# SBUF layout: 32-byte gaps between the split-operand buffers, and a new home for the attention page-weight buffer

A Trainium2 kernel in raw Bass, reviewed for correctness before it was run.

## The reference

~~~python
import math, functools
import jax, jax.numpy as jnp
from jax import lax
import numpy as np
D_MODEL = 1024
BATCH = 1
SEQ = 512
DEPTH = 2
DEC_BATCH = 8
DEC_SEQ = 8
PAST_LEN = 256
PAGE_SIZE = 128
N_A = DEPTH // 2
N_B = DEPTH - N_A
D_FF = ((8 * D_MODEL // 3 + 127) // 128) * 128
P_DIM = 256
H_A = 8
DK = 128
DV = 128
QKV_DIM = H_A * (2 * DK + DV)
PROJ_A = QKV_DIM + H_A * DV + 2 * H_A
CONV_W = 4
CHUNK = 64
H_B = 16
HD_B = D_MODEL // H_B
Q_BLOCK = 128
SB_BIAS_INIT = -8.0
EPS = 1e-6
kernel_name = "yoco_gdn_stickbreaking_macaron_step"
def _rms_norm(x, g):
    xf = x.astype(jnp.float32)
    y = xf * lax.rsqrt(jnp.mean(xf * xf, axis=-1, keepdims=True) + EPS)
    return (y * g.astype(jnp.float32)).astype(x.dtype)
def _l2norm(x):
    return x * lax.rsqrt(jnp.sum(x * x, axis=-1, keepdims=True) + EPS)
def _swiglu(h, w_in, w_out):
    gu = h @ w_in
    gate, up = gu[..., :D_FF], gu[..., D_FF:]
    return (jax.nn.silu(gate) * up) @ w_out
def _gated_delta_chunked(q, k, v, g, beta, s0):
    f32 = jnp.float32
    bsz, t_len, h, dk = q.shape
    dv = v.shape[-1]
    c = min(CHUNK, t_len)
    pad = (-t_len) % c
    q = _l2norm(q.astype(f32)) * (dk ** -0.5)
    k = _l2norm(k.astype(f32))
    v = v.astype(f32)
    g = g.astype(f32)
    beta = beta.astype(f32)
    if pad:
        pw = ((0, 0), (0, pad), (0, 0), (0, 0))
        q, k, v = jnp.pad(q, pw), jnp.pad(k, pw), jnp.pad(v, pw)
        g, beta = jnp.pad(g, pw[:3]), jnp.pad(beta, pw[:3])
    n = (t_len + pad) // c
    def blk(t):
        return jnp.moveaxis(t.reshape((bsz, n, c, h) + t.shape[3:]), 3, 1)
    q, k, v, g, beta = blk(q), blk(k), blk(v), blk(g), blk(beta)
    gc = jnp.cumsum(g, axis=-1)
    incl = jnp.tril(jnp.ones((c, c), dtype=bool))
    strict = jnp.tril(jnp.ones((c, c), dtype=bool), -1)
    diff = gc[..., :, None] - gc[..., None, :]
    decay = jnp.where(incl, jnp.exp(jnp.where(incl, diff, 0.0)), 0.0)
    kb = k * beta[..., None]
    m = jnp.where(strict, jnp.einsum('bhnid,bhnjd->bhnij', kb, k) * decay, 0.0)
    eye = jnp.eye(c, dtype=f32)
    rhs = jnp.concatenate([v * beta[..., None], kb * jnp.exp(gc)[..., None]], axis=-1)
    sol = lax.linalg.triangular_solve(eye + m, rhs, left_side=True, lower=True,
                                      unit_diagonal=True)
    u, w = sol[..., :dv], sol[..., dv:]
    qk = jnp.where(incl, jnp.einsum('bhnid,bhnjd->bhnij', q, k) * decay, 0.0)
    q_dec = q * jnp.exp(gc)[..., None]
    k_dec = k * jnp.exp(gc[..., -1:] - gc)[..., None]
    g_tot = jnp.exp(gc[..., -1])
    def step(s, xs):
        u_n, w_n, qk_n, qd_n, kd_n, gt_n = xs
        v_new = u_n - jnp.einsum('bhck,bhkv->bhcv', w_n, s)
        o_n = (jnp.einsum('bhck,bhkv->bhcv', qd_n, s)
               + jnp.einsum('bhcs,bhsv->bhcv', qk_n, v_new))
        s = s * gt_n[..., None, None] + jnp.einsum('bhck,bhcv->bhkv', kd_n, v_new)
        return s, o_n
    xs = tuple(jnp.moveaxis(t, 2, 0) for t in (u, w, qk, q_dec, k_dec, g_tot))
    s_fin, o = lax.scan(step, s0.astype(f32), xs)
    o = jnp.moveaxis(jnp.moveaxis(o, 0, 2), 1, 3).reshape(bsz, n * c, h, dv)[:, :t_len]
    return o, s_fin
def _gdn_mixer(h, conv_prev, s0, w_in, w_conv, a_log, dt_bias, o_norm, w_out):
    bsz, t_len, _ = h.shape
    proj = h @ w_in
    qkv = proj[..., :QKV_DIM]
    gate = proj[..., QKV_DIM:QKV_DIM + H_A * DV]
    a_in = proj[..., QKV_DIM + H_A * DV:QKV_DIM + H_A * DV + H_A]
    b_in = proj[..., QKV_DIM + H_A * DV + H_A:]
    xp = jnp.concatenate([conv_prev.astype(qkv.dtype), qkv], axis=1)
    conv = xp[:, 0:t_len] * w_conv[0]
    for j in range(1, CONV_W):
        conv = conv + xp[:, j:j + t_len] * w_conv[j]
    conv = jax.nn.silu(conv)
    new_conv = xp[:, t_len:]
    q = conv[..., :H_A * DK].reshape(bsz, t_len, H_A, DK)
    k = conv[..., H_A * DK:2 * H_A * DK].reshape(bsz, t_len, H_A, DK)
    v = conv[..., 2 * H_A * DK:].reshape(bsz, t_len, H_A, DV)
    beta = jax.nn.sigmoid(b_in.astype(jnp.float32))
    g = -jnp.exp(a_log.astype(jnp.float32)) * jax.nn.softplus(
        a_in.astype(jnp.float32) + dt_bias.astype(jnp.float32))
    o, s_new = _gated_delta_chunked(q, k, v, g, beta, s0)
    o = _rms_norm(o.astype(h.dtype), o_norm) * jax.nn.silu(gate.reshape(bsz, t_len, H_A, DV))
    return o.reshape(bsz, t_len, H_A * DV) @ w_out, new_conv, s_new.astype(h.dtype)
def _stick_breaking(q, k, v, bias, q_start):
    f32 = jnp.float32
    t_q = q.shape[1]
    qb = min(Q_BLOCK, t_q)
    scale = HD_B ** -0.5
    bias_f = bias.astype(f32)[None, :, None, None]
    outs = []
    for s0 in range(0, t_q, qb):
        s1 = min(s0 + qb, t_q)
        n_keys = q_start + s1
        kb, vb = k[:, :n_keys], v[:, :n_keys]
        z = jnp.einsum('bqhd,bkhd->bhqk', q[:, s0:s1].astype(f32), kb.astype(f32)) * scale + bias_f
        q_pos = q_start + s0 + jnp.arange(s1 - s0)
        k_pos = jnp.arange(n_keys)
        mask = k_pos[None, :] < q_pos[:, None]
        log_keep = jnp.where(mask, jax.nn.log_sigmoid(-z), 0.0)
        after = lax.cumsum(log_keep, axis=3, reverse=True) - log_keep
        att = jnp.where(mask, jnp.exp(jax.nn.log_sigmoid(z) + after), 0.0)
        outs.append(jnp.einsum('bhqk,bkhd->bqhd', att.astype(v.dtype), vb))
    return jnp.concatenate(outs, axis=1)
def _sb_mixer(h, k_all, v_all, q_start, w_q, bias, w_o):
    bsz, t_len, _ = h.shape
    q = (h @ w_q).reshape(bsz, t_len, H_B, HD_B)
    o = _stick_breaking(q, k_all, v_all, bias, q_start)
    return o.reshape(bsz, t_len, H_B * HD_B) @ w_o
def _trunk(x, p, conv0, rec0, k_past, v_past, w):
    bsz, t_len, _ = x.shape
    q_start = 0 if k_past is None else k_past.shape[1]
    convs, recs = [], []
    k_all = v_all = k_new = v_new = None
    for i in range(DEPTH):
        x = x + 0.5 * _swiglu(_rms_norm(x, w['ffn1_norm'][i]), w['ffn1_w_in'][i], w['ffn1_w_out'][i])
        h = _rms_norm(x, w['mix_norm'][i])
        if i < N_A:
            y, c_new, s_new = _gdn_mixer(h, conv0[i], rec0[i], w['a_w_in'][i], w['a_conv'][i],
                                         w['a_A_log'][i], w['a_dt_bias'][i], w['a_o_norm'][i],
                                         w['a_w_out'][i])
            convs.append(c_new)
            recs.append(s_new)
        else:
            y = _sb_mixer(h, k_all, v_all, q_start, w['b_w_q'][i - N_A], w['b_bias'][i - N_A],
                          w['b_w_o'][i - N_A])
        x = x + y
        x = x + 0.5 * _swiglu(_rms_norm(x, w['ffn2_norm'][i]), w['ffn2_w_in'][i], w['ffn2_w_out'][i])
        x = x + (p[i] @ w['ple_w_in'][i]) * jax.nn.sigmoid(
            _rms_norm(x, w['ple_norm'][i]) @ w['ple_w_gate'][i])
        if i == N_A - 1:
            kv = _rms_norm(x, w['kv_norm']) @ w['w_kv']
            k_new = kv[..., :H_B * HD_B].reshape(bsz, t_len, H_B, HD_B)
            v_new = kv[..., H_B * HD_B:].reshape(bsz, t_len, H_B, HD_B)
            if k_past is None:
                k_all, v_all = k_new, v_new
            else:
                k_all = jnp.concatenate([k_past.astype(k_new.dtype), k_new], axis=1)
                v_all = jnp.concatenate([v_past.astype(v_new.dtype), v_new], axis=1)
    y = _rms_norm(x, w['final_norm'])
    return y, jnp.stack(convs), jnp.stack(recs), k_new, v_new
def setup_inputs(seed: int = 0) -> dict:
    key = jax.random.key(seed)
    keys = iter(jax.random.split(key, 48))
    f32 = jnp.float32
    def nrm(shape, scale=1.0):
        return jax.random.normal(next(keys), shape, f32) * scale
    def gain(shape):
        return 1.0 + 0.02 * jax.random.normal(next(keys), shape, f32)
    n_pages = PAST_LEN // PAGE_SIZE
    n_used = DEC_BATCH * n_pages
    n_phys = n_used + max(1, n_used // 4)
    page_table = jax.random.permutation(next(keys), n_phys)[:n_used].reshape(
        DEC_BATCH, n_pages).astype(jnp.int32)
    dt = jax.random.uniform(next(keys), (N_A, H_A), f32, minval=0.001, maxval=0.1)
    return {
        'x_prompt': nrm((BATCH, SEQ, D_MODEL)),
        'x_sample': nrm((DEC_BATCH, DEC_SEQ, D_MODEL)),
        'cache_k': nrm((n_phys, PAGE_SIZE, H_B, HD_B)),
        'cache_v': nrm((n_phys, PAGE_SIZE, H_B, HD_B)),
        'state_conv': nrm((N_A, DEC_BATCH, CONV_W - 1, QKV_DIM)),
        'state_rec': nrm((N_A, DEC_BATCH, H_A, DK, DV), 0.1),
        'page_table': page_table,
        'p_prompt': nrm((DEPTH, BATCH, SEQ, P_DIM)),
        'p_sample': nrm((DEPTH, DEC_BATCH, DEC_SEQ, P_DIM)),
        'ffn1_norm': gain((DEPTH, D_MODEL)),
        'ffn1_w_in': nrm((DEPTH, D_MODEL, 2 * D_FF), D_MODEL ** -0.5),
        'ffn1_w_out': nrm((DEPTH, D_FF, D_MODEL), D_FF ** -0.5),
        'mix_norm': gain((DEPTH, D_MODEL)),
        'ffn2_norm': gain((DEPTH, D_MODEL)),
        'ffn2_w_in': nrm((DEPTH, D_MODEL, 2 * D_FF), D_MODEL ** -0.5),
        'ffn2_w_out': nrm((DEPTH, D_FF, D_MODEL), D_FF ** -0.5),
        'ple_w_in': nrm((DEPTH, P_DIM, D_MODEL), P_DIM ** -0.5),
        'ple_norm': gain((DEPTH, D_MODEL)),
        'ple_w_gate': nrm((DEPTH, D_MODEL, D_MODEL), D_MODEL ** -0.5),
        'a_w_in': nrm((N_A, D_MODEL, PROJ_A), D_MODEL ** -0.5),
        'a_conv': nrm((N_A, CONV_W, QKV_DIM), CONV_W ** -0.5),
        'a_A_log': jnp.log(jax.random.uniform(next(keys), (N_A, H_A), f32, minval=1.0, maxval=16.0)),
        'a_dt_bias': dt + jnp.log(-jnp.expm1(-dt)),
        'a_o_norm': gain((N_A, DV)),
        'a_w_out': nrm((N_A, H_A * DV, D_MODEL), (H_A * DV) ** -0.5),
        'kv_norm': gain((D_MODEL,)),
        'w_kv': nrm((D_MODEL, 2 * H_B * HD_B), D_MODEL ** -0.5),
        'b_w_q': nrm((N_B, D_MODEL, H_B * HD_B), D_MODEL ** -0.5),
        'b_bias': SB_BIAS_INIT + 0.5 * jax.random.normal(next(keys), (N_B, H_B), f32),
        'b_w_o': nrm((N_B, H_B * HD_B, D_MODEL), (H_B * HD_B) ** -0.5),
        'final_norm': gain((D_MODEL,)),
    }
def reference(x_prompt, x_sample, cache_k, cache_v, state_conv, state_rec, page_table,
              p_prompt, p_sample, ffn1_norm, ffn1_w_in, ffn1_w_out, mix_norm, ffn2_norm,
              ffn2_w_in, ffn2_w_out, ple_w_in, ple_norm, ple_w_gate, a_w_in, a_conv, a_A_log,
              a_dt_bias, a_o_norm, a_w_out, kv_norm, w_kv, b_w_q, b_bias, b_w_o, final_norm):
    w = dict(ffn1_norm=ffn1_norm, ffn1_w_in=ffn1_w_in, ffn1_w_out=ffn1_w_out,
             mix_norm=mix_norm, ffn2_norm=ffn2_norm, ffn2_w_in=ffn2_w_in,
             ffn2_w_out=ffn2_w_out, ple_w_in=ple_w_in, ple_norm=ple_norm,
             ple_w_gate=ple_w_gate, a_w_in=a_w_in, a_conv=a_conv, a_A_log=a_A_log,
             a_dt_bias=a_dt_bias, a_o_norm=a_o_norm, a_w_out=a_w_out, kv_norm=kv_norm,
             w_kv=w_kv, b_w_q=b_w_q, b_bias=b_bias, b_w_o=b_w_o, final_norm=final_norm)
    bp = x_prompt.shape[0]
    conv0_p = [jnp.zeros((bp, CONV_W - 1, QKV_DIM), x_prompt.dtype) for _ in range(N_A)]
    rec0_p = [jnp.zeros((bp, H_A, DK, DV), x_prompt.dtype) for _ in range(N_A)]
    y_prompt, conv_prompt, rec_prompt, k_prompt, v_prompt = _trunk(
        x_prompt, p_prompt, conv0_p, rec0_p, None, None, w)
    db, n_pages = page_table.shape
    k_past = cache_k[page_table].reshape(db, n_pages * cache_k.shape[1], H_B, HD_B)
    v_past = cache_v[page_table].reshape(db, n_pages * cache_v.shape[1], H_B, HD_B)
    conv0_s = [state_conv[i] for i in range(N_A)]
    rec0_s = [state_rec[i] for i in range(N_A)]
    y_sample, conv_sample, rec_sample, k_sample, v_sample = _trunk(
        x_sample, p_sample, conv0_s, rec0_s, k_past, v_past, w)
    return (y_prompt, y_sample, conv_prompt, rec_prompt, k_prompt, v_prompt,
            conv_sample, rec_sample, k_sample, v_sample)
_drawn_inputs = setup_inputs
def setup_inputs(seed=0):
    import zlib
    import numpy as np
    out = dict(_drawn_inputs(seed))
    spreads = {}
    factors = {'cache_k': 6.458,
     'cache_v': 5.067,
     'ffn1_norm': 4.573,
     'ffn2_norm': 6.459,
     'ple_norm': 200.0,
     'a_o_norm': 5.499,
     'kv_norm': 7.838,
     'b_w_q': 5.923,
     'b_bias': 8.0,
     'b_w_o': 3.625,
     'final_norm': 21.015}
    for name, (base, spread) in spreads.items():
        noise = np.random.default_rng([zlib.crc32(name.encode()), seed]).standard_normal(out[name].shape)
        drawn = base * np.exp(spread * noise) if base else spread * noise
        out[name] = __import__('jax').numpy.asarray(drawn.astype(out[name].dtype))
    for name, factor in factors.items():
        out[name] = (out[name] * factor).astype(out[name].dtype)
    return out
~~~

## The kernel before

This version passed the check below.

Parts that the change does not touch are left out, as marked.

~~~python
from contextlib import ExitStack
import concourse.bass as bass
from concourse import mybir
F32 = mybir.dt.float32
F32R = mybir.dt.float32r
I32 = mybir.dt.int32
ALU = mybir.AluOpType
ACT = mybir.ActivationFunctionType
ds = bass.ds
P = 128
NEG_BIG = -1.0e30
SOFTPLUS_CAP = 40.0
EPS = 1e-6
SLOT = 2048
class Step:
    def __init__(self, kind, stats=False, after=None, sums=False, fills=(), layer=0, units=0, ka=0, kb=0, loads=None,
                 view=None, rhs=None, dst=None, scale=1.0, coef=1.0):
        self.kind = kind
        self.stats = stats
        self.after = after
        self.sums = sums
        self.fills = fills
# ... lines 23 to 28 left out
def program(nc, A, O):
    _, TP, D = A["x_prompt"].shape
    NB, TD, _ = A["x_sample"].shape
    TS = NB * TD
    T = TP + TS
    HC = T // 2
    C0 = 320
    KD = D // P
    FF = A["ffn1_w_in"].shape[2] // 2
    FT = FF // P
    PK = A["p_prompt"].shape[-1] // P
    QKV = A["a_conv"].shape[-1]
    CT = QKV // P
    HA = A["a_A_log"].shape[-1]
    CW = A["a_conv"].shape[1]
    CP = CW - 1
    DH = P
    PROJ = A["a_w_in"].shape[-1]
    HB = A["b_bias"].shape[-1]
    HD = D // HB
    PT = TP // P
    NT = PT + 1
    NPG = A["page_table"].shape[1]
    NPHYS, PGS = A["cache_k"].shape[:2]
    assert (T, HC, KD, HA, CW, PK, NPG, HD, PGS, TS) == (576, 288, 8, 8, 4, 2, 2, 64, 128, 64) and CT == 3 * HA
    XP = CP + TP + NB * (CP + TD)
    XC = XP - CP
    GROUPS = [(0, KD), (KD, KD), (2 * KD, FT - 2 * KD)]
    AB0 = PROJ - P
    RB = 96
    NR = P - RB
    RA = NR - 2 * HA
    ctx = ExitStack()
    with ctx:
        base = (nc.sbuf_base + 31) // 32 * 32
        room = (nc.sbuf_usable_end - 64 - base) // 32 * 32
        def size(shape):
            n = 4
            for s in shape[1:]:
                n *= s
            return (n + 31) // 32 * 32
        class Region:
            def __init__(self, start, end):
                self.at, self.end = start, end
            def take(self, name, shape, dt=F32):
                t = nc.alloc_sbuf_tensor_at(name, shape, dt, offset=base + self.at)
                self.at += size(shape)
                assert self.at <= self.end, (name, self.at, self.end)
                return t
        def sem(name):
            return ctx.enter_context(nc.semaphore(name))
        whole = Region(0, room)
        xT = whole.take("xT", [P, KD, T])
        w_hi = whole.take("w_hi", [P, 2, KD, P], F32R)
        w_lo = whole.take("w_lo", [P, 2, KD, P], F32R)
        raw = whole.take("raw", [P, 2, SLOT])
        p_hi = whole.take("p_hi", [P, PK, T], F32R)
        p_lo = whole.take("p_lo", [P, PK, T], F32R)
        norm0 = whole.at
        rs = whole.take("rs", [P, T])
        ssum = whole.take("ssum", [P, T])
        std = whole.take("std", [P, T])
        norm1 = whole.at
        ident = whole.take("ident", [P, P])
        ones = whole.take("ones", [P, P])
        triu = whole.take("triu", [P, P])
        tril = whole.take("tril", [P, P])
        ident_r = whole.take("ident_r", [P, P], F32R)
        future = whole.take("future", [P, P], F32R)
        same = whole.take("same", [TS, TS])
        triu_s = whole.take("triu_s", [TS, TS])
        lt_s = whole.take("lt_s", [TS, TS])
        neg_lt_s = whole.take("neg_lt_s", [TS, TS])
        eps = whole.take("eps", [P, 1])
        gain = whole.take("gain", [P, 10 * KD + 1])
        bias_b = whole.take("bias_b", [P, HB])
        pages = whole.take("pages", [1, NB * NPG], I32)
        scratch0 = whole.at
        gate_s = whole.take("gate_s", [P, T])
        up_s = whole.take("up_s", [P, T])
        gate_f = whole.take("gate_f", [P, T])
        hid_f = whole.take("hid_f", [P, T])
        sqb = whole.take("sqb", [P, 2, T])
        hx0 = whole.at
        hx_hi = whole.take("hx_hi", [P, KD, T], F32R)
        hx_lo = whole.take("hx_lo", [P, KD, T], F32R)
        hx1 = whole.at
        hid_hi = whole.take("hid_hi", [P, KD, T], F32R)
        hid_lo = whole.take("hid_lo", [P, KD, T], F32R)
        tail0 = whole.at
        r = Region(hx1, tail0)
        x_rows = r.take("x_rows", [P, NT, D])
        gain_rows = r.take("gain_rows", [10 * KD + 1, P])
        r = Region(hx1, room)
        qkv = r.take("qkv", [P, CT, T])
        gates = r.take("gates", [P, HA, T])
        small0 = r.at
        lm = r.take("lm", [P, 7, P])
        conv_w = r.take("conv_w", [P, CW, CT])
        neg_le = r.take("neg_le", [P, P])
        neg_le_s = r.take("neg_le_s", [TS, TS])
        a_col = r.take("a_col", [P, 1])
        ea_col = r.take("ea_col", [P, 1])
        dt_col = r.take("dt_col", [P, 1])
        e32 = r.take("e32", [P, 32])
        hot = r.take("hot", [P, 31])
        small1 = r.at
        xpad = r.take("xpad", [P, 2, XP])
        old_T = r.take("old_T", [P, CT, NB * CP])
        r = Region(scratch0, hx0)
        cv = r.take("cv", [P, 2, XP])
        new_T = r.take("new_T", [P, CT, CP + NB * CP])
        r = Region(hx0, hx1)
        new_rows = r.take("new_rows", [CP + NB * CP, QKV])
        r = Region(tail0, room)
        kT = r.take("kT", [P, KD, T])
        v_tok = r.take("v_tok", [P, NT, D])
        tail1 = r.at
        p_f, p_rows = [], []
        for layer, r in enumerate((Region(tail0, small0), Region(tail1, room))):
            p_f.append(r.take(f"p_f{layer}", [P, PK, T]))
            p_rows.append(r.take(f"p_rows{layer}", [P, NT, PK * P]))
            if layer == 0:
                conv_rows = r.take("conv_rows", [CW * CT, P])
                old_rows = r.take("old_rows", [NB * CP, QKV])
        vT = Region(hx1, tail0).take("vT", [P, KD, T])
        tok_out = Region(hx1 + KD * size([P, T]), tail0).take("tok_out", [P, 2, D])
        r = Region(hx0, tail0)
        yT = r.take("yT", [P, KD, T])
        r = Region(hx1, tail0)
        qT = r.take("qT", [P, KD, T])
        pin = Region(hx1, tail0).take("pin", [P, KD, T])
        r = Region(small1, room)
        ab = r.take("ab", [P, T])
        after_ab = r.at
        ps = ctx.enter_context(nc.psum_tensor("ps", [P, 8, 512], F32))
        flat = ps[:].rearrange("p b n -> p (b n)")
        PARTS = ((0, C0), (C0, T))
        TILE = tuple(flat[:, 1024 * m + 512 - C0:1024 * m + 512 - C0 + T] for m in range(2))
        HALF = ps[:, 0:2, 0:HC]
        STAT = ps[:, 4:6, 0:HC]
        def halves(ap):
            return ap.rearrange("p (c n) -> p c n", c=2)
        def seqs(ap, n=TD):
            return ap.rearrange("p (b t) -> p b t", t=n)
        raw_in = [sem("raw_in0"), sem("raw_in1")]
        w_hi_done = sem("w_hi_done")
        w_lo_done = sem("w_lo_done")
        tile_done = sem("tile_done")
        evac = [sem("evac_a"), sem("evac_b")]
        silu_done = sem("silu_done")
        hid_mul = sem("hid_mul")
        hid_hi_done = sem("hid_hi_done")
        hid_done = sem("hid_done")
        hx_hi_done = sem("hx_hi_done")
        hx_done = sem("hx_done")
        ple_mul = sem("ple_mul")
        x_add = sem("x_add")
        sq_done = sem("sq_done")
        ssum_zero = sem("ssum_zero")
        ssum_done = sem("ssum_done")
        stat_done = sem("stat_done")
        std_done = sem("std_done")
        rs_done = sem("rs_done")
        const_zero = sem("const_zero")
        const_done = sem("const_done")
        x_in = sem("x_in")
        gain_in = sem("gain_in")
        small_in = sem("small_in")
        col_in = sem("col_in")
        old_in = sem("old_in")
        p_in = sem("p_in")
        setup_tr = sem("setup_tr")
        setup_ev = sem("setup_ev")
        p_tr = sem("p_tr")
        p_ev = sem("p_ev")
        p_hi_done = sem("p_hi_done")
        p_done = sem("p_done")
        y_done = sem("y_done")
        stored = sem("stored")
        pad_ready = sem("pad_ready")
        tap_done = sem("tap_done")
        conv_step = sem("conv_step")
        conv_done = sem("conv_done")
        new_done = sem("new_done")
        tok_tr = sem("tok_tr")
        tok_ev = [sem("tok_ev_vector"), sem("tok_ev_scalar")]
        tok_stored = [sem("tok_stored0"), sem("tok_stored1")]
        def pair_loads(w, col0, k0=0, k=KD):
            wv = w.rearrange("(k p) n -> p k n", p=P)
            half = k // 2
            def view(slot):
                return slot[:, 0:k * 2 * P].rearrange("p (k n) -> p k n", n=2 * P)
# ... lines 222 to 234 left out
        EARLY_FILLS = 10
        SETUP_FILLS = 13
# ... lines 237 to 239 left out
        HX, HID, PR = (hx_hi, hx_lo), (hid_hi, hid_lo), (p_hi, p_lo)
# ... lines 241 to 255 left out
        def ple(layer, after):
            product("pin", KD // 2, PK, PK, pair_loads(A["ple_w_in"][layer], 0, 0, PK), PR)
            product("ple", KD // 2, KD, KD, pair_loads(A["ple_w_gate"][layer], 0), HX, stats=True, after=after, sums=True)
        def rows_of(src, dst):
            out = []
            for i in range(NT):
                n = P if i < PT else TS
                for half in range(2):
                    to = (tok_out[0:n, i % 2] if dst is None else dst[0:n, i])[:, half * D // 2:(half + 1) * D // 2]
                    out.append(([src[:, KD // 2 * half + q, i * P:i * P + n] for q in range(KD // 2)], to, i))
            return out
# ... lines 267 to 279 left out
        product("lin", KD // 2, KD, KD, pair_loads(A["w_kv"], 0), HX, stats=True, dst=kT, scale=1.0)
        product("lin", KD // 2, KD, KD, pair_loads(A["w_kv"], D), HX, dst=vT, scale=1.0)
        stage("kvout", after=FFN1 + KD, fills=rows_of(kT, None) + rows_of(vT, v_tok))
        ffn("ffn1", 1, MIX + KD, stats=False, between=("p",))
        product("lin", KD // 2, KD, KD, pair_loads(A["b_w_q"][0], 0), HX, stats=True, dst=qT, scale=HD ** -0.5)
# ... lines 285 to 395 left out
        LEVELS = 7
        S_LEVELS = 3
# ... lines 398 to 411 left out
                eng.wait_ge(*order[name])
        steps("gdn_tensor", "tok_ab gc_all bc_s kk_s qk_s vt_s kt_s xtr_s am1_s dm1_s dtm1_s am2_s dtm2_s wm_s ut_s "
                            "sw_s vtr_s om_s " + " ".join(f"su{h}_s" for h in range(HA)))
        steps("gdn_vector", "z sp g tokc0 tokc1 rec rows_gc rows_gcs rows_be rows_bes cst0 cst1 rlo0 rlo32 rlo64 kdx0 kdx1 be0 be1 "
                            "mq_s mk_s mg_s mb_s qn_s kn_s kb_s qd_s dsub_s dneg_s mt_s qkm_s vb_s kbg_s kd_s gts_s "
                            "mo0_s xt0_s mo1_s xu1_s xtu1_s mo2_s xtu2_s vnt_s os_s vnc_s osum_s "
                            + "vnm0_s " + " ".join(f"vnm{h}_s upd{h - 1}_s" for h in range(1, HA)) + f" upd{HA - 1}_s orec ilo")
        steps("gdn_scalar", "ea e l sg std16 rhi0 rhi32 rhi64 ex0 ex1 exk0 exk1 eb_s dexp_s xc_s acp1_s acp2_s wn_s utc_s ostd ihi e32r")
        steps("gdn_pool", " ".join(f"stg{h}_s" for h in range(HA)))
        g = {n: sem("gdn_" + n) for n in (
            "square", "summed", "sel", "bc", "qn", "kn", "kb", "dsub", "eb", "dexp", "qd", "vcopy", "kk", "qk", "vt", "kt",
            "mt", "qkm", "vb", "kbg", "kd", "mo", "xtr", "xc", "am", "acp", "dm", "dtm", "xu", "xtu", "wm", "wn",
            "vm", "vcp", "om", "ocp", "sm", "su", "osq", "osum", "bco", "of", "og")}
        prompt_state_out = sem("prompt_state_out")
        sample_states_in = sem("sample_states_in")
        sample_states_out = sem("sample_states_out")
        r = Region(small1, room)
        r.at = after_ab
        rows = r.take("rows", [P, T])
        over_sg = Region(r.at, r.at + size([P, T]))
        sg = r.take("sg", [P, T])
        tokc = r.take("tokc", [P, NT, 2 * NR])
        sel = r.take("sel", [P, 2, 2, P], F32R)
        cst = r.take("cst", [P, 2 * PT * HA + 2 * HA])
        est = r.take("est", [P, 2 * PT * HA + 2 * HA])
        bec = r.take("bec", [P, NT * HA])
        kdc = r.take("kdc", [P, NT * HA])
        state = over_sg.take("state", [P, 2, DH])
        gts = over_sg.take("gts", [P, HA * NB])
        e32_r = over_sg.take("e32_r", [P, HA], F32R)
        r = Region(norm0, norm1)
        rows_hi = r.take("rows_hi", [P, TP], F32R)
        rows_lo = r.take("rows_lo", [P, TP], F32R)
        C_G, C_B = RA, NR + RA + HA
        C_E, C_S = PT * HA, 2 * PT * HA
        r = Region(scratch0, hx1)
        z_buf, e_buf, l_buf, std16 = (r.take(n, [P, T]) for n in ("z_buf", "e_buf", "l_buf", "std16"))
        sqk = r.take("sqk", [P, 2, T])
        r = Region(scratch0, hx1)
        names = ("knT", "kbT", "qnT", "qdT", "dx", "mt", "x", "xt", "vb", "kbg", "kd", "qkm")
        lane = [{n: r.take(f"{n}{a}", [P, PT, P]) for n in names} for a in range(2)]
        for a in range(2):
            lane[a]["vn"] = r.take(f"vn{a}", [P, P])
            lane[a]["A"], lane[a]["mo"], lane[a]["wn"], lane[a]["eb"], lane[a]["vc"] = (
                lane[a][n] for n in ("kbT", "dx", "x", "mt", "x"))
        r = Region(scratch0, hx1)
        vnm = [r.at]
        kn_s, kb_s = r.take("kn_s", [P, HA, TS]), r.take("kb_s", [P, HA, TS])
        vnm.append(r.at)
        qn_s, eb_s = r.take("qn_s", [P, HA, TS]), r.take("eb_s", [P, HA, TS])
        vnm = [Region(v, r.at).take(f"vnm{n}", [TS, NB, DH]) for n, v in enumerate(vnm)]
        wq_s = r.take("wq_s", [P, HA * NB, 2 * TD])
        dx_s, mt_s, x_s, xt_s, qkm_s = (r.take(n, [P, HA, TS]) for n in ("dx_s", "mt_s", "x_s", "xt_s", "qkm_s"))
        vb_s, kbg_s, kd_s = (r.take(n, [TS, HA, DH]) for n in ("vb_s", "kbg_s", "kd_s"))
        vnT_s, oT_s = (r.take(n, [P, HA, TS]) for n in ("vnT_s", "oT_s"))
        A_s, mo_s, vn_s = eb_s, dx_s, kbg_s
        r = Region(scratch0, hx0)
        ostd = r.take("ostd", [P, T])
        osq = Region(r.at, hx0).take("osq", [P, 2, T])
        inv_hi = r.take("inv_hi", [P, T], F32R)
        inv_lo = r.take("inv_lo", [P, T], F32R)
        r = Region(hx1 + 2 * HA * size([P, T]), small0)
        of = r.take("of", [P, 4, T])
        og = r.take("og", [P, 4, T])
        def st(h):
            return qkv[:, HA + 2 * h:HA + 2 * h + 2, 0:TP].rearrange("p c (b d) -> p c b d", d=DH)
        def st1(h, b):
            return qkv[:, HA + 2 * h + b // PT, (b % PT) * DH:(b % PT + 1) * DH]
        def bank(n, k=1):
            return ps[:, n] if k == 1 else ps[:, n:n + k].rearrange("p b n -> p (b n)")
        def by_head(ap):
            return ap.rearrange("p (h t) -> p h t", h=HA)
        def cnt(hp, a, per_head, n):
            return hp * (2 * per_head) + (2 * n + a + 1)
        def dyn(ap, at):
            return ap[:, ds(at, 1)].squeeze(1)
        def gdn_sp(sp, s):
            with sp.Fori(0, HA // 2) as hp:
                for a in range(2):
                    sp.wait_ge(g["su"], cnt(hp, a, PT, PT - 1))
                    sp.dma_start(O["rec_prompt"][0, 0][ds(hp * 2 + a, 1)].squeeze(0), state[:, a]).then_inc(prompt_state_out, 16)
            sp.wait_ge(g["vt"], HA)
            sp.wait_ge(g["kn"], HA)
            for h in range(HA):
                src = A["state_rec"][0].rearrange("b h k v -> h k b v")[h]
                for c in range(2):
                    sp.dma_start(st(h)[:, c], src[:, c * PT:(c + 1) * PT]).then_inc(sample_states_in, 16)
            for h in range(HA):
                after(sp, f"upd{h}_s")
                dst = O["rec_sample"][0].rearrange("b h k v -> h k b v")[h]
                for c in range(2):
                    sp.dma_start(dst[:, c * PT:(c + 1) * PT], st(h)[:, c]).then_inc(sample_states_out, 16)
        def gdn_pool(pool, s):
            def mask(hp, a, level):
                L = lane[a]
                if level == 0:
                    pool.wait_ge(g["mt"], hp * 2 + (a + 1))
                    pool.wait_ge(g["qkm"], hp * 2 + (a + 1))
                elif level == 1:
                    pool.wait_ge(g["xtu"], cnt(hp, a, LEVELS, 0))
                else:
                    pool.wait_ge(g["am"], cnt(hp, a, LEVELS - 1, level - 2))
                nc.gpsimd.tensor_tensor(L["mo"][:], L["mt"][:], lm[:, level].unsqueeze(1).to_broadcast((P, PT, P)),
                                        ALU.mult).then_inc(g["mo"], 1)
            pool.wait_ge(tile_done, 2 * s.n["unit"])
            with pool.Fori(0, HA // 2) as hp:
                for a in range(2):
                    for n in range(2):
                        nc.gpsimd.tensor_copy(sel[:, a, n], e32[:, ds(hp * 2 + (a + n * HA), 1)].to_broadcast((P, P))
                                              ).then_inc(g["sel"], 1)
                for level in range(LEVELS):
                    for a in range(2):
                        mask(hp, a, level)
            for h in range(HA):
                pool.wait_ge(sample_states_in, 32 * HA)
                after(pool, "sw_s", "gts_s")
                gt = gts[:, h * NB:(h + 1) * NB].rearrange("p (c b) -> p c b", c=2).unsqueeze(3).to_broadcast((P, 2, PT, DH))
                done(f"stg{h}_s", nc.gpsimd.tensor_tensor(st(h), st(h), gt, ALU.mult))
            for h in range(HA):
                pool.wait_ge(g["of"], h + 1)
                if h >= 4:
                    pool.wait_ge(hid_done, s.n["hid"] + h - 3)
                nc.gpsimd.tensor_tensor(og[:, h % 4], of[:, h % 4], gates[:, h], ALU.mult).then_inc(g["og"], 1)
        def gdn_act(act, s):
            R = slice(RB, P)
# ... lines 537 to 564 left out
            with act.Fori(0, HA // 2) as hp:
                for a in range(2):
                    L = lane[a]
# ... lines 568 to 570 left out
                for a in range(2):
                    L = lane[a]
# ... lines 573 to 619 left out
        def gdn_dve(dve, s):
            R = slice(RB, P)
# ... lines 622 to 656 left out
            with dve.Fori(0, HA // 2) as hp:
# ... lines 658 to 689 left out
                for level in range(LEVELS):
                    for a in range(2):
                        L = lane[a]
# ... lines 693 to 712 left out
            S = slice(0, TS)
# ... lines 714 to 796 left out
        def gdn_pe(pe, s):
# ... lines 798 to 828 left out
            with pe.Fori(0, HA // 2) as hp:
# ... lines 830 to 862 left out
                for level in range(1, LEVELS):
                    for a in range(2):
                        L = lane[a]
# ... lines 866 to 874 left out
                    for a in range(2):
                        L = lane[a]
# ... lines 877 to 887 left out
                for a in range(2):
                    L = lane[a]
# ... lines 890 to 894 left out
                for i in range(PT):
                    for a in range(2):
                        L = lane[a]
# ... lines 898 to 906 left out
                    for a in range(2):
                        L = lane[a]
# ... lines 909 to 936 left out
                after(pe, f"acp{level}_s", f"xtu{level - 1}_s" if level > 1 else "xt0_s", "mt_s", "qkm_s")
                if level < S_LEVELS - 1:
                    heads(f"dm{level}_s", 4, lambda h: xt_s[0:TS, h], lambda h: A_s[0:TS, h])
                heads(f"dtm{level}_s", 5, lambda h: A_s[0:TS, h], lambda h: xt_s[0:TS, h])
            after(pe, f"xtu{S_LEVELS - 1}_s", "kbg_s", "vb_s", "kd_s")
            heads("wm_s", 2, lambda h: kbg_s[:, h], lambda h: xt_s[0:TS, h], rows_=P)
            heads("ut_s", 3, lambda h: vb_s[:, h], lambda h: xt_s[0:TS, h], rows_=P)
            after(pe, "wn_s", "qd_s")
            pe.wait_ge(sample_states_in, 32 * HA)
            sw = bank(6, 2).rearrange("p (x t) -> p x t", t=2 * TD)
            for h in range(HA):
                for b in range(NB):
                    last = mm(sw[:, h * NB + b], st1(h, b), wq_s[:, h * NB + b], start=True, stop=True)
            done("sw_s", last)
            after(pe, "vnt_s")
            heads("vtr_s", 0, lambda h: vnT_s[:, h], None, w=DH, transposed=True)
            after(pe, "vnc_s")
            heads("om_s", 2, lambda h: vn_s[:, h], lambda h: qkm_s[0:TS, h], rows_=P)
            after(pe, "os_s", f"xtu{S_LEVELS - 1}_s")
            for h in range(HA):
                after(pe, f"vnm{h}_s")
                if h >= 2:
                    after(pe, f"upd{h - 2}_s")
                for half in range(2):
                    last = mm(bank(4 + 2 * (h % 2) + half), kd_s[:, h], vnm[h % 2][:, half * PT:(half + 1) * PT].rearrange("p b d -> p (b d)"),
                              start=True, stop=True)
                done(f"su{h}_s", last)
            after(pe, "vnc_s")
            for h in range(HA):
                pe.wait_ge(g["osq"], h + 1)
                for half in range(2):
                    last = mm(HALF[0:HA, half], hot[:, 15 - h:15 - h + HA], osq[:, h % 2, half * HC:(half + 1) * HC],
                              start=h == 0, stop=h == HA - 1)
                last.then_inc(g["osum"], 1)
            after(pe, "ostd", f"upd{HA - 1}_s", "ilo", "e32r")
            for h in range(HA):
                if h >= 4:
                    pe.wait_ge(g["of"], h - 3)
                for half in range(2):
                    row_h = e32_r[0:HA, h:h + 1].to_broadcast((HA, P))
                    mm(norm_bank(h)[:, half], row_h, inv_hi[0:HA, half * HC:(half + 1) * HC], start=True, stop=False)
                    last = mm(norm_bank(h)[:, half], row_h, inv_lo[0:HA, half * HC:(half + 1) * HC], start=False, stop=True)
                last.then_inc(g["bco"], 1)
            pe.wait_ge(g["of"], HA)
        NP = HB // 2
        HS = 2 * TS
        PGC = HB * TD
        ZW = 5 * 512
        at = {n: sem("at_" + n) for n in (
            "zero", "q_sample", "minus", "new_out", "k_tr", "z_page", "zb_page", "zc_page", "e_page", "l_page", "max_page",
            "r_page", "sub_page", "att_page", "o_page", "o_sum", "o_hi_page", "o_lo_page",
            "c_first", "z", "zc", "e", "l", "max", "r", "att", "o_head")}
        k_page_in = sem("k_page_in")
        v_page_in = sem("v_page_in")
        k_ev = [sem("k_ev_scalar"), sem("k_ev_vector")]
        r = Region(hx0, hx1)
        q_blocks = r.take("q_blocks", [P, NP, 2, NB, TD])
        ls = r.take("ls", [P, 2, ZW])
        att = r.take("att", [P, ZW])
        minus_tril = r.take("minus_tril", [P, P])
        minus_ones = r.take("minus_ones", [P, P])
        r = Region(scratch0, hx0)
        k_page = [r.take(f"k_page{n}", [P, D]) for n in range(NPG)]
        v_page = [r.take("v_page0", [P, D])]
        o_sum = r.take("o_sum", [P, NP, TD])
        r = Region(tail1, room)
        v_page.append(r.take("v_page1", [P, D]))
        zb_page = r.take("zb_page", [P, NPG, PGC])
        ls_page = r.take("ls_page", [P, NPG, PGC])
        zb_new = Region(r.at, room).take("zb_new", [TS, HB, TS])
        kT_page = r.take("kT_page", [P, NPG, NP, P])
        r = Region(norm0, norm1)
        ls_new = r.take("ls_new", [TS, HB, TS])
        o_new = r.take("o_new", [P, NP, NB, TD])
        steps("at_tensor", "zn rn on")
        steps("at_vector", "zbn zcn maxn keepn maskn subn")
        steps("at_scalar", "en ln attn")
        scores = ps[:, 0:5].rearrange("p b n -> p (b n)")
        O_BANK, K_BANK, PAGE_BANK = 5, 6, 7
        BANK_A, BANK_B, BANK_C = (0, 1024), (512, 1536), 2048
        QC = TP // 2
        def keys(t, a, b):
            first = (BANK_A[a], BANK_B[a], BANK_C + a * QC, BANK_B[a] + TP - P)[b]
            return t[:, first:first + TP - b * P]
        def bank_of(t, first):
            return t[:, first:first + 512]
        def bias_of(n, a):
            return bias_b[:, 2 * n + a:2 * n + a + 1]
        def attend_sp(sp, s):
            sp.wait_ge(small_in, 32)
            sp.wait_ge(ssum_done, KD * s.n["sum"])
            sp.wait_ge(hid_done, s.n["hid"])
            sp.wait_ge(p_done, 2 * PK)
            for b in range(NB):
                number = [sp.value_load(pages[0:1, n:n + 1], min_val=0, max_val=NPHYS - 1) for n in range(b * NPG, (b + 1) * NPG)]
                if b:
                    sp.wait_ge(at["k_tr"], 4 * b)
                for n in range(NPG):
                    sp.dma_start(k_page[n][:], A["cache_k"][ds(number[n], 1)].squeeze(0).rearrange("s h d -> s (h d)")
                                 ).then_inc(k_page_in, 16)
                if b:
                    sp.wait_ge(at["o_page"], b)
                for n in range(NPG):
                    sp.dma_start(v_page[n][:], A["cache_v"][ds(number[n], 1)].squeeze(0).rearrange("s h d -> s (h d)")
                                 ).then_inc(v_page_in, 16)
        def attend_pool(pool, s):
            pool.wait_ge(small_in, 32)
            pool.wait_ge(tile_done, 2 * s.n["unit"])
            nc.gpsimd.memset(q_blocks[:], 0.0).then_inc(at["zero"], 1)
            nc.gpsimd.tensor_scalar(minus_tril[:], tril[:], -1.0, 0.0, ALU.mult, ALU.add).then_inc(at["minus"], 1)
            nc.gpsimd.memset(minus_ones[:], -1.0).then_inc(at["minus"], 1)
            pool.wait_ge(at["zero"], 1)
            pool.wait_ge(at["minus"], 2)
            for m in range(2):
                pool.wait_ge(evac[m], s.n["unit"] if m == 0 else s.n["eb"])
            for a in range(2):
                rows_ = slice(a * HD, (a + 1) * HD)
                nc.gpsimd.tensor_copy(q_blocks[rows_, :, a].rearrange("p f b t -> p f (b t)"), qT[rows_, :, TP:T]
                                      ).then_inc(at["q_sample"], 1)
            pool.wait_ge(at["o_lo_page"], 2 * NB)
        def attend_act(act, s):
            nc.scalar.preload_act_table_set("natural_log_exp_and_others")
            def exps(n, banks, g):
                for first in banks:
                    g += 1
                    part = bank_of(ls[:, n % 2], first)
                    act.wait_ge(at["zc"], 5 * n + g)
                    nc.scalar.activation(part, part, ACT.Exp).then_inc(at["e"], 1)
            def lns(n, banks, g):
# ... lines 1066 to 1078 left out
            def page_weights(n):
                act.wait_ge(at["sub_page"], n + 1)
                nc.scalar.activation(zb_page[:], zb_page[:], ACT.Exp).then_inc(at["att_page"], 1)
            def page_output(n):
                act.wait_ge(at["o_sum"], n + 1)
# ... lines 1084 to 1130 left out
        def attend_dve(dve, s):
# ... lines 1132 to 1155 left out
            def page_sub(n):
                dve.wait_ge(at["r_page"], n + 1)
                tt(zb_page[:], zb_page[:], ps[:, PAGE_BANK, NPG * PGC:].rearrange("p (n x) -> p n x", n=NPG), ALU.subtract
                   ).then_inc(at["sub_page"], 1)
            def page_output(n):
                dve.wait_ge(at["o_page"], n + 1)
                for a in range(2):
                    rows_ = slice(a * HD, (a + 1) * HD)
                    last = tt(o_sum[rows_], ps[rows_, PAGE_BANK, 0:PGC].rearrange("p (f h t) -> p f h t", h=2, t=TD)[:, :, a],
                              o_new[rows_, :, n], ALU.add)
                last.then_inc(at["o_sum"], 1)
# ... lines 1167 to 1188 left out
            for n in range(NP):
# ... lines 1190 to 1214 left out
                dve.wait_ge(at["z_page"], n + 1)
                for pg in range(NPG):
                    last = tt(zb_page[:, pg].rearrange("p (h t) -> p h t", t=TD),
                              ps[:, PAGE_BANK, pg * PGC:(pg + 1) * PGC].rearrange("p (h t) -> p h t", t=TD), lowered(bias_b[:], TD), ALU.add)
                last.then_inc(at["zb_page"], 1)
                dve.wait_ge(at["zb_page"], n + 1)
                nc.vector.tensor_scalar(ls_page[:], zb_page[:], SOFTPLUS_CAP, None, ALU.min).then_inc(at["zc_page"], 1)
                dve.wait_ge(at["l_page"], n + 1)
                tt(ls_page[:], ls_page[:], zb_page[:], ALU.max).then_inc(at["max_page"], 1)
            page_sub(NP - 1)
            page_output(NP - 1)
            page_output_lo(NP - 1)
        def attend_pe(pe, s):
# ... lines 1228 to 1256 left out
            def page_scores(n):
                for m in range(2):
                    pe.wait_ge(k_ev[m], 2 * n + 2)
                pe.wait_ge(at["o_sum"], n)
                for pg in range(NPG):
                    for f in range(NP):
                        c0 = (pg * NP + f) * 2 * TD
# ... lines 1264 to 1266 left out
            def page_sums(n):
                pe.wait_ge(at["max_page"], n + 1)
                r_out = ps[:, PAGE_BANK, NPG * PGC:]
                mm(r_out, tril[:], ls_page[:].rearrange("p n x -> p (n x)"), start=True, stop=False, skip_group_check=True)
                mm(r_out[:, 0:PGC], ones[:], ls_page[:, 1], start=False, stop=False, skip_group_check=True)
                newer = ls_new[:].rearrange("p h (b t) -> p h b t", t=TD)[:, :, n]
                for pg in range(NPG):
                    last = mm(r_out[:, pg * PGC:(pg + 1) * PGC].rearrange("p (h t) -> p h t", t=TD), ones[0:TS], newer,
                              start=False, stop=pg == NPG - 1, skip_group_check=True)
                last.then_inc(at["r_page"], 1)
            def page_outputs(n):
                pe.wait_ge(v_page_in, 32 * (n + 1))
                pe.wait_ge(at["att_page"], n + 1)
                for pg in range(NPG):
                    for f in range(NP):
                        c = slice(f * 2 * TD, (f + 1) * 2 * TD)
                        last = mm(ps[:, PAGE_BANK, c], v_page[pg][:, f * P:(f + 1) * P], zb_page[:, pg, c],
                                  start=pg == 0 and f == 0, stop=pg == NPG - 1, skip_group_check=True)
                last.then_inc(at["o_page"], 1)
            def score(n, a, b, first):
# ... lines 1287 to 1420 left out
        def _(sp):
# ... lines 1422 to 1443 left out
            def store_rows(s, first, prompt, sample, src=None):
                for i in range(NT):
# ... lines 1446 to 1450 left out
                    if src is None:
                        store(dst, tok_out[0:n, i % 2], tok_stored[i % 2])
                    else:
                        store(dst, src[0:n, i])
# ... lines 1455 to 1582 left out
        def _(act):
            for s in plan:
                def body(i, r, split):
                    N = unit_no(s, i, r)
# ... lines 1587 to 1659 left out
        def _(dve):
# ... lines 1661 to 1663 left out
            for s in plan:
                def body(i, r, split):
                    N = unit_no(s, i, r)
# ... lines 1667 to 1733 left out
                    elif s.kind == "lin":
                        for m in range(2):
# ... lines 1736 to 1740 left out
                            split_lo(dve, split, m)
                    elif s.kind == "pin":
                        for m in range(2):
                            dve.wait_ge(tile_done, (tile_a, tile_b)[m])
                            nc.vector.tensor_copy(pin[:, ds(u * 2 + m, 1)].squeeze(1), TILE[m]).then_inc(evac[m], 1)
                            split_lo(dve, split, m)
                    elif s.kind == "ple":
# ... lines 1748 to 1750 left out
                        for m in range(2):
# ... lines 1752 to 1758 left out
                            dve.wait_ge(silu_done, u * 2 + (s.n["gs"] + m + 1))
                            nc.vector.tensor_tensor(prod[:], pin[:, ds(j, 1)].squeeze(1), buf[:], ALU.mult).then_inc(ple_mul, 1)
                            dve.wait_ge(ple_mul, u * 2 + (KD * s.n["ple"] + m + 1))
                            x = xT[:, ds(j, 1)].squeeze(1)
# ... lines 1763 to 1890 left out
_OUTS = ["y_prompt", "y_sample", "conv_prompt", "rec_prompt", "k_prompt", "v_prompt",
         "conv_sample", "rec_sample", "k_sample", "v_sample"]
def kernel(**inputs):
# ... lines 1894 to 1899 left out
    for name, value in inputs.items():
        a = _np.ascontiguousarray(value)
        arrays[f"in_{name}"] = a
        ins[name] = nc.dram_tensor(f"in_{name}", a.shape, _mybir.dt.from_np(a.dtype), kind="ExternalInput").ap()
# ... lines 1904 to 1912 left out
    outs = {n: nc.dram_tensor(f"out_{n}", tuple(shapes[n]), F32, kind="ExternalOutput").ap() for n in _OUTS}
# ... lines 1914 to 1917 left out
~~~

## The change

The change puts a 32-byte gap between `hx_hi` and `hx_lo`, between the hx and hid pairs, and between `hid_hi` and `hid_lo`, so that no two of these high/low operand buffers touch. Buffers that share the hid area are re-anchored at the new `hid0`, which keeps `qkv`, `qT`, `pin` and `vT` aligned with `hid_hi`. The gaps push the tail up, so `zb_page` moves from the tail into the free kilobyte at the end of the hx area that attention already reuses. Instructions and semaphores stay as they were.

~~~diff
--- before.py
+++ after.py
@@ -110,17 +110,21 @@
         hid_f = whole.take("hid_f", [P, T])
         sqb = whole.take("sqb", [P, 2, T])
         hx0 = whole.at
         hx_hi = whole.take("hx_hi", [P, KD, T], F32R)
+        whole.at += 32
         hx_lo = whole.take("hx_lo", [P, KD, T], F32R)
         hx1 = whole.at
+        whole.at += 32
+        hid0 = whole.at
         hid_hi = whole.take("hid_hi", [P, KD, T], F32R)
+        whole.at += 32
         hid_lo = whole.take("hid_lo", [P, KD, T], F32R)
         tail0 = whole.at
-        r = Region(hx1, tail0)
+        r = Region(hid0, tail0)
         x_rows = r.take("x_rows", [P, NT, D])
         gain_rows = r.take("gain_rows", [10 * KD + 1, P])
-        r = Region(hx1, room)
+        r = Region(hid0, room)
         qkv = r.take("qkv", [P, CT, T])
         gates = r.take("gates", [P, HA, T])
         small0 = r.at
         lm = r.take("lm", [P, 7, P])
@@ -150,15 +154,15 @@
             p_rows.append(r.take(f"p_rows{layer}", [P, NT, PK * P]))
             if layer == 0:
                 conv_rows = r.take("conv_rows", [CW * CT, P])
                 old_rows = r.take("old_rows", [NB * CP, QKV])
-        vT = Region(hx1, tail0).take("vT", [P, KD, T])
-        tok_out = Region(hx1 + KD * size([P, T]), tail0).take("tok_out", [P, 2, D])
+        vT = Region(hid0, tail0).take("vT", [P, KD, T])
+        tok_out = Region(hid0 + KD * size([P, T]), tail0).take("tok_out", [P, 2, D])
         r = Region(hx0, tail0)
         yT = r.take("yT", [P, KD, T])
-        r = Region(hx1, tail0)
+        r = Region(hid0, tail0)
         qT = r.take("qT", [P, KD, T])
-        pin = Region(hx1, tail0).take("pin", [P, KD, T])
+        pin = Region(hid0, tail0).take("pin", [P, KD, T])
         r = Region(small1, room)
         ab = r.take("ab", [P, T])
         after_ab = r.at
         ps = ctx.enter_context(nc.psum_tensor("ps", [P, 8, 512], F32))
@@ -469,9 +473,9 @@
         ostd = r.take("ostd", [P, T])
         osq = Region(r.at, hx0).take("osq", [P, 2, T])
         inv_hi = r.take("inv_hi", [P, T], F32R)
         inv_lo = r.take("inv_lo", [P, T], F32R)
-        r = Region(hx1 + 2 * HA * size([P, T]), small0)
+        r = Region(hid0 + 2 * HA * size([P, T]), small0)
         of = r.take("of", [P, 4, T])
         og = r.take("og", [P, 4, T])
         def st(h):
             return qkv[:, HA + 2 * h:HA + 2 * h + 2, 0:TP].rearrange("p c (b d) -> p c b d", d=DH)
@@ -994,15 +998,15 @@
         ls = r.take("ls", [P, 2, ZW])
         att = r.take("att", [P, ZW])
         minus_tril = r.take("minus_tril", [P, P])
         minus_ones = r.take("minus_ones", [P, P])
+        zb_page = r.take("zb_page", [P, NPG, PGC])
         r = Region(scratch0, hx0)
         k_page = [r.take(f"k_page{n}", [P, D]) for n in range(NPG)]
         v_page = [r.take("v_page0", [P, D])]
         o_sum = r.take("o_sum", [P, NP, TD])
         r = Region(tail1, room)
         v_page.append(r.take("v_page1", [P, D]))
-        zb_page = r.take("zb_page", [P, NPG, PGC])
         ls_page = r.take("ls_page", [P, NPG, PGC])
         zb_new = Region(r.at, room).take("zb_new", [TS, HB, TS])
         kT_page = r.take("kT_page", [P, NPG, NP, P])
         r = Region(norm0, norm1)
~~~

## The check

The check is the build for the chip, then a run in the instruction-level simulator with its race detector on. The run must end, and the outputs must be finite and agree with the reference within bounds. The ways it can end:

A. it passes
B. a data race: two accesses to the same memory (SBUF, PSUM or DRAM) that nothing orders, a PSUM bank conflict among them
C. a semaphore race: a wait that different increments can meet, or an increment or clear that is not ordered with a wait and can change what the wait sees
D. deadlock or hang: instructions wait on each other for ever, whether the build finds the cycle, the simulator stops, or the run times out
E. NaN or inf turns up in an output or on the way
F. wrong values: finite, but they differ from the reference by more than the check allows
G. a read of memory that was never written or still holds another tile's data, or an access out of bounds
H. the build refuses the kernel: no space, an operand or instruction that the hardware rules do not allow, or a check of the builder such as low-precision accumulation
I. the chip stops the program with an error

## The review, before the run

Only addresses change. No shown wait, increment, loop or operand shape is touched, so counts and semaphore order carry over from the version that passed. The open questions are space and aliasing.

**Space (bytes per partition).**
- `hx0` = 85760, `hx1` = 122656, `hid0` = 122688, `tail0` = 159584, `tail1` = 198496.
- Previously the highest end was `kT_page`: 198400 + 4096 + 1024 + 1024 + 8192 = 212736. That passed `assert self.at <= self.end`, so `room` ≥ 212736.
- Now `kT_page` ends at 211808. With `zb_page` left in the tail it would have ended at 212832, which is not known to fit.
- The GDN chain from `small1` = 201504 ends with `kdc` at 212704, inside the proven room by 32 bytes.
- hx area in attention: `q_blocks` 4096, `ls` 20480, `att` 10240, two masks 1024, `zb_page` 1024. The sum is 36864 of 36896.
- GDN lanes need 50176 of 50720. `p_rows1` ends at 208224, and `p_f0` through `old_rows` fit below `small0` = 196416.
- Every offset stays a multiple of 32, so the 4-byte alignment rule holds.

**`zb_page` in the hx area.** It now lies inside `hx_lo[:, 7]`.
- The last readers of the old bytes are the matmuls of the `b_w_q` product. The DVE's first write follows `dve.wait_ge(at["z_page"], n + 1)`, an increment PE makes after that product.
- The last reader of the new bytes is `page_outputs(7)` on PE, which increments `o_page`. The sums, the hid operands, the `b_w_o` product and then the next hx writes all follow it. `att`, also read by PE, already relied on this order.
- Reuse between trips is unchanged. `page_scores` waits on `o_sum`, which follows `o_page`.
- Both `[P, PGC]` pages are fully written before they are read, so no NaN fill is exposed.

**Shifted tail buffers.** `ls_page` now sits where `zb_page` was, over the end of `p_f1` and the start of `p_rows1`. The DVE wrote there before, long after the p split. `zb_new` and `kT_page` still start together, so their handover is unchanged.

**Buffers aligned with hid.** `qkv`, `qT`, `pin`, `vT` and `x_rows` start at `hid0`, exactly where `hid_hi` starts, so in-place reuse by channel keeps its match. `qT` ends at `hid0` + 18432 and `hid_lo` starts at +18464. `tok_out` spans +18432 to +26624 and meets `hid_lo` channels 0 to 3, as before.

**Least trusted place: `of` against `hid_lo`.** `of` starts at `hid0 + 2 * HA * size([P, T])` = `hid0` + 36864, but `hid_lo` now ends at +36896. The last eight columns of `hid_lo[:, 7]` therefore alias `of[:, 0, 0:8]`, which were disjoint before.
- Slot 0 of `of` serves heads 0 and 4 only.
- `hid_lo[:, 7]` is derived from `og` of head 7. The pool increments `og` once per head in order, so its eighth increment comes after its read of `of` slot 0 for head 4.
- No later head writes slot 0. The low part is therefore neither clobbered nor racing, provided the split of head 7 waits for its own `og`, which it needs for its data.

**`hid_lo` over sample states.** `hid_lo[:, h]` now spills 32 bytes into qkv channel 9+h. Channels 8 to 23 hold sample states that are still being stored. `of` itself covers channels 16 to 19 from head 0, so the existing code must already wait for the `sample_states_out` stores before that point. The exact wait is in lines left out; a wait finer than the full count is the one way this spill could race.

**`p_f0` over qkv.** It now starts 32 bytes into channel 16 and touches the first 32 bytes of channel 18. The layer-0 split of p should precede the projection that writes these channels, and channel 16 already carried that hazard.

PSUM, matmul groups and numerics are untouched.

Chances: A 0.92, B 0.04, C 0.005, D 0.005, E 0.005, F 0.01, G 0.005, H 0.01, I 0.

Forecast: A

## The result

The version passed the check. It also gave the right result on a Trainium2 chip.

## An earlier try

An earlier version of this change failed with a data race:

~~~text
RaceCondition: Single-core race (core 0)
WRITE(hid_hi_79) without proper synchronization with prior op READ(qkv_83) which is DVE instruction #682, but this WRITE is only synchronized with DVE instructions through #681.
Prior Instruction I-6676 : DVE TensorScalarPtr wait:S[gdn_bco]>=2 out=[dt.float32@of_178_set+576:[[2304, 128], [1, 576]]] in=[dt.float32@qkv_83_set+576:[[13824, 128], [1, 576]], dt.float32@gain_69_set+80:[[81, 128], [1, 1]], dt.float32@ps_set+1024:[[4096, 128], [512, 2], [1, 288]]] op0=AluOpType.mult reverse0=False op1=AluOpType.mult reverse1=False apply_transpose=False is_tensor_scalar_addr=False is_scalar_tensor_tensor=True is_tensor_tensor_scan=False negate_second_output=False  update:S[gdn_of]++1
Current Instruction I-3176 : ACT Activation wait:S[gdn_og]>=1 out=[dt.float32r@hid_hi_79_set:[[4608, 128], [1, 576]]] in=[dt.float32@og_179_set:[[2304, 128], [1, 576]], 0, 1, 0] func=ActivationFunctionType.Copy  update:S[hid_hi_done]++1
~~~

From that version to this one:

~~~diff
--- before.py
+++ after.py
@@ -109,26 +109,27 @@
         gate_f = whole.take("gate_f", [P, T])
         hid_f = whole.take("hid_f", [P, T])
         sqb = whole.take("sqb", [P, 2, T])
         hx0 = whole.at
         hx_hi = whole.take("hx_hi", [P, KD, T], F32R)
         whole.at += 32
         hx_lo = whole.take("hx_lo", [P, KD, T], F32R)
         hx1 = whole.at
         whole.at += 32
+        hid0 = whole.at
         hid_hi = whole.take("hid_hi", [P, KD, T], F32R)
         whole.at += 32
         hid_lo = whole.take("hid_lo", [P, KD, T], F32R)
         tail0 = whole.at
-        r = Region(hx1, tail0)
+        r = Region(hid0, tail0)
         x_rows = r.take("x_rows", [P, NT, D])
         gain_rows = r.take("gain_rows", [10 * KD + 1, P])
-        r = Region(hx1, room)
+        r = Region(hid0, room)
         qkv = r.take("qkv", [P, CT, T])
         gates = r.take("gates", [P, HA, T])
         small0 = r.at
         lm = r.take("lm", [P, 7, P])
         conv_w = r.take("conv_w", [P, CW, CT])
         neg_le = r.take("neg_le", [P, P])
         neg_le_s = r.take("neg_le_s", [TS, TS])
         a_col = r.take("a_col", [P, 1])
         ea_col = r.take("ea_col", [P, 1])
@@ -148,25 +149,25 @@
         v_tok = r.take("v_tok", [P, NT, D])
         tail1 = r.at
         p_f, p_rows = [], []
         for layer, r in enumerate((Region(tail0, small0), Region(tail1, room))):
             p_f.append(r.take(f"p_f{layer}", [P, PK, T]))
             p_rows.append(r.take(f"p_rows{layer}", [P, NT, PK * P]))
             if layer == 0:
                 conv_rows = r.take("conv_rows", [CW * CT, P])
                 old_rows = r.take("old_rows", [NB * CP, QKV])
-        vT = Region(hx1, tail0).take("vT", [P, KD, T])
-        tok_out = Region(hx1 + KD * size([P, T]), tail0).take("tok_out", [P, 2, D])
+        vT = Region(hid0, tail0).take("vT", [P, KD, T])
+        tok_out = Region(hid0 + KD * size([P, T]), tail0).take("tok_out", [P, 2, D])
         r = Region(hx0, tail0)
         yT = r.take("yT", [P, KD, T])
-        r = Region(hx1, tail0)
+        r = Region(hid0, tail0)
         qT = r.take("qT", [P, KD, T])
-        pin = Region(hx1, tail0).take("pin", [P, KD, T])
+        pin = Region(hid0, tail0).take("pin", [P, KD, T])
         r = Region(small1, room)
         ab = r.take("ab", [P, T])
         after_ab = r.at
         ps = ctx.enter_context(nc.psum_tensor("ps", [P, 8, 512], F32))
         flat = ps[:].rearrange("p b n -> p (b n)")
         PARTS = ((0, C0), (C0, T))
         TILE = tuple(flat[:, 1024 * m + 512 - C0:1024 * m + 512 - C0 + T] for m in range(2))
         HALF = ps[:, 0:2, 0:HC]
         STAT = ps[:, 4:6, 0:HC]
@@ -467,19 +468,19 @@
         dx_s, mt_s, x_s, xt_s, qkm_s = (r.take(n, [P, HA, TS]) for n in ("dx_s", "mt_s", "x_s", "xt_s", "qkm_s"))
         vb_s, kbg_s, kd_s = (r.take(n, [TS, HA, DH]) for n in ("vb_s", "kbg_s", "kd_s"))
         vnT_s, oT_s = (r.take(n, [P, HA, TS]) for n in ("vnT_s", "oT_s"))
         A_s, mo_s, vn_s = eb_s, dx_s, kbg_s
         r = Region(scratch0, hx0)
         ostd = r.take("ostd", [P, T])
         osq = Region(r.at, hx0).take("osq", [P, 2, T])
         inv_hi = r.take("inv_hi", [P, T], F32R)
         inv_lo = r.take("inv_lo", [P, T], F32R)
-        r = Region(hx1 + 2 * HA * size([P, T]), small0)
+        r = Region(hid0 + 2 * HA * size([P, T]), small0)
         of = r.take("of", [P, 4, T])
         og = r.take("og", [P, 4, T])
         def st(h):
             return qkv[:, HA + 2 * h:HA + 2 * h + 2, 0:TP].rearrange("p c (b d) -> p c b d", d=DH)
         def st1(h, b):
             return qkv[:, HA + 2 * h + b // PT, (b % PT) * DH:(b % PT + 1) * DH]
         def bank(n, k=1):
             return ps[:, n] if k == 1 else ps[:, n:n + k].rearrange("p b n -> p (b n)")
         def by_head(ap):
~~~

## Which parts matter

Each of these was run through the same check:

- the change without its part at lines 154 to 160 (from `vT = Region(hx1, tail0).take("vT", [P, KD, T])`) of the kernel before: passed the check
- the change without its part at lines 473 to 473 (from `r = Region(hx1 + 2 * HA * size([P, T]), small0)`) of the kernel before: passed the check

## Why

The pass rests mostly on one equality: `qkv` and `hid_hi` start at the same byte. `r = Region(hid0, room)` places `qkv`, and `hid_hi` is taken right after `hid0 = whole.at`. Each channel is 576 × 4 = 2304 bytes, so `hid_hi[:, h]` covers exactly `qkv[:, h]`.

**Order of that in-place reuse.**
- The vector engine reads `qkv[:, h]` to write `of` and increments `of`.
- The pool engine waits with `pool.wait_ge(g["of"], h + 1)`, multiplies and increments `og`.
- The scalar engine waits on `og` and writes `hid_hi`, as the tool message shows (`wait:S[gdn_og]>=1`).

This chain covers the vector read of head h and of no later head.

**The slip, shown by the earlier try.** There `qkv` stayed at `hx1` and `hid_hi` began at `hx1 + 32`. `hid_hi[:, 0]` then covered `hx1 + 32` to `hx1 + 2336`, while `qkv[:, 1]` begins at `hx1 + 2304`. The 32 shared bytes were read by the vector engine for head 1 (`qkv_83_set+576`, one channel in) and written by the scalar engine for head 0. `og` at 1 orders that write only through head 0's vector instruction. This is what the detector reported: synchronised through #681, not #682.

**`of` against `hid_lo`.** `of` starts at `hid0` + 36864 and `hid_lo` ends at `hid0` + 36896, so 8 columns of `hid_lo[:, 7]` alias slot 0 of `of`. Slot 0 serves heads 0 and 4. Data for `hid_lo[:, 7]` needs the eighth `og`, which the pool engine issues after its read for head 4. The run without the line 473 part put `of` at `hx1` + 36864 and doubled the overlap to 64 bytes. It also passed, so this line is not needed for the check.

**`qT`, `pin`, `vT`, `tok_out`.** The run without the lines 154 to 160 part left them at `hx1`, 32 bytes off from `hid_hi`, and passed. Their re-anchoring is therefore not needed for the check either. Which waits make that offset harmless is in lines left out.

**`zb_page`.** In the hx area, 4096 + 20480 + 10240 + 1024 + 1024 = 36864 of 36896 bytes are used, so it fits. It lies over `hx_lo[:, 7]`. Its first write follows `dve.wait_ge(at["z_page"], n + 1)`. Its matmul readers finish before `last.then_inc(at["o_page"], 1)`, and the next trip's scores wait on `o_sum`, which follows. Left in the tail, the layout would have ended at 212832, beyond the 212736 that the old version proves. Whether that would have been refused is not run.

**Space elsewhere.** The gated-delta buffers end with `kdc` at 212704, inside 212736. All offsets shift by multiples of 32, which meets the start-alignment rule of the Trainium skill's "SBUF — State Buffer" page.

**Not settled.**
- Re-anchoring `qkv` alone was not run. The message names `qkv`, and the two other parts tested were not needed, so it is the likely whole cure. `x_rows` was not tested separately.
- The new 32-byte spill of `hid_lo[:, h]` into channel 9 + h reaches sample-state bytes. The pass shows it is ordered; the wait itself is in lines left out.
- Nothing shown says what the gaps gain, since the version without them also passed.

## On a chip

The result states that this version also gave the right result on a Trainium2 chip, so the basic question is closed. That agreement does not show how results hold under other timings or repeated runs, nor whether the gaps change anything on the chip; on these, nothing is shown.

## The review in hindsight

The forecast of a pass was right. The deciding step was: "`qkv`, `qT`, `pin`, `vT` and `x_rows` start at `hid0`, exactly where `hid_hi` starts, so in-place reuse by channel keeps its match." The earlier try failed because that match was lost for `qkv`.

The space sums hold as well: 212704 for `kdc`, 36864 of 36896 for the hx area, 211808 for `kT_page`. The argument about `of` slot 0 is also correct, and the run without the line 473 part supports it, since it passed with twice the overlap.

One real flaw is weight. The match got a single sentence, without the chain from the vector engine through the pool engine to the scalar engine that makes it necessary. It also put `qT`, `pin` and `vT` on a par with `qkv`, although the kernel passes with those three 32 bytes off. "Least trusted place" went to `of` against `hid_lo`, which tolerates the overlap, while a 32-byte slip of `qkv` is a race. The printed `pool.wait_ge(g["of"], h + 1)` already pointed to a handover per head, with no slack for a spill into the next channel; the vector read of `qkv` and the scalar wait are in lines left out, and only the tool message shows them.

## What to carry to other kernels

When padding is inserted into a hand-placed memory layout, list every buffer that overlays the moved ones and compare start addresses channel by channel. Where one buffer overwrites another in place under a per-channel semaphore, moving the overwriting buffer up by 32 bytes makes its channel h touch channel h + 1 where channels are packed, and a semaphore counted per channel need not cover that. An overlap can also be harmless, as with `of` here; check that waits order every earlier read and write of the shared bytes before the overwriting write, and every later write after the last read of the new data. Add up the end address of every region again and compare it with the largest end known to fit.
